# A change to a kernel

A Trainium2 kernel in raw Bass. Each change is traced through the code before it is run; then its result is given, and at the end why.

## The inputs

From the reference program:

~~~python
D_MODEL = 1024
BATCH = 1
SEQ = 512
DEPTH = 2
ATT_HEADS = 8
ATT_KV_HEADS = 2
HEAD_DIM = 64
WINDOW = 128
ROT_DIM = HEAD_DIM // 4
ROPE_THETA = 500000.0
SGU_GROUPS = 8
SGU_GROUP_DIM = 64
CHUNK = 128
CONV_WIDTH = 3
CONV_DIM = D_MODEL
D_FF = 2816
PLE_DIM = 256
N_EVEN = (DEPTH + 1) // 2
N_ODD = DEPTH // 2
ALPHA = (2 * DEPTH) ** 0.25
BETA = (8 * DEPTH) ** -0.25
LN_EPS = 1e-5
Q_W = ATT_HEADS * HEAD_DIM
KV_W = ATT_KV_HEADS * HEAD_DIM
SGU_W = SGU_GROUPS * SGU_GROUP_DIM
AB_IN = Q_W + 2 * KV_W + 2 * SGU_W
AB_OUT = Q_W + SGU_W
kernel_name = "hybrid_gmlp_swa_shortconv_deepnorm"
_drawn_inputs = setup_inputs
def setup_inputs(seed: int = 0) -> dict:
    key = jax.random.key(seed)
    ks = jax.random.split(key, 24)
    nrm = jax.random.normal
    f32 = jnp.float32
    x = nrm(ks[0], (BATCH, SEQ, D_MODEL), f32)
    p = nrm(ks[1], (DEPTH, BATCH, SEQ, PLE_DIM), f32)
    offset = jax.random.randint(ks[2], (BATCH, 1), 0, 4096, dtype=jnp.int32)
    positions = offset + jnp.arange(SEQ, dtype=jnp.int32)[None, :]
    ln_g = 1.0 + 0.02 * nrm(ks[3], (DEPTH, 3, D_MODEL), f32)
    ln_b = 0.02 * nrm(ks[4], (DEPTH, 3, D_MODEL), f32)
    ffn_w_gate = nrm(ks[5], (DEPTH, 2, D_MODEL, D_FF), f32) * D_MODEL ** -0.5
    ffn_w_up = nrm(ks[6], (DEPTH, 2, D_MODEL, D_FF), f32) * D_MODEL ** -0.5
    ffn_w_down = nrm(ks[7], (DEPTH, 2, D_FF, D_MODEL), f32) * (D_FF ** -0.5 * BETA)
    ab_w_in = nrm(ks[8], (N_EVEN, D_MODEL, AB_IN), f32) * D_MODEL ** -0.5
    ab_sinks = nrm(ks[9], (N_EVEN, ATT_HEADS), f32)
    sgu_ln_g = 1.0 + 0.02 * nrm(ks[10], (N_EVEN, SGU_W), f32)
    sgu_ln_b = 0.02 * nrm(ks[11], (N_EVEN, SGU_W), f32)
    sgu_w_s = nrm(ks[12], (N_EVEN, SGU_GROUPS, CHUNK, CHUNK), f32) * CHUNK ** -0.5
    sgu_b_s = 1.0 + 0.1 * nrm(ks[13], (N_EVEN, SGU_GROUPS, CHUNK), f32)
    ab_w_out = nrm(ks[14], (N_EVEN, AB_OUT, D_MODEL), f32) * (AB_OUT ** -0.5 * BETA)
    sc_w_in = nrm(ks[15], (N_ODD, D_MODEL, 3 * CONV_DIM), f32) * D_MODEL ** -0.5
    sc_conv_w = nrm(ks[16], (N_ODD, CONV_WIDTH, CONV_DIM), f32) * CONV_WIDTH ** -0.5
    sc_w_out = nrm(ks[17], (N_ODD, CONV_DIM, D_MODEL), f32) * (CONV_DIM ** -0.5 * BETA)
    ple_w_proj = nrm(ks[18], (DEPTH, PLE_DIM, D_MODEL), f32) * PLE_DIM ** -0.5
    ple_w_gate = nrm(ks[19], (DEPTH, D_MODEL, D_MODEL), f32) * D_MODEL ** -0.5
    return {"x": x, "p": p, "positions": positions, "ln_g": ln_g, "ln_b": ln_b,
            "ffn_w_gate": ffn_w_gate, "ffn_w_up": ffn_w_up, "ffn_w_down": ffn_w_down,
            "ab_w_in": ab_w_in, "ab_sinks": ab_sinks, "sgu_ln_g": sgu_ln_g, "sgu_ln_b": sgu_ln_b,
            "sgu_w_s": sgu_w_s, "sgu_b_s": sgu_b_s, "ab_w_out": ab_w_out,
            "sc_w_in": sc_w_in, "sc_conv_w": sc_conv_w, "sc_w_out": sc_w_out,
            "ple_w_proj": ple_w_proj, "ple_w_gate": ple_w_gate}
def setup_inputs(seed=0):
    import zlib
    import numpy as np
    out = dict(_drawn_inputs(seed))
    spreads = {}
    factors = {'ab_sinks': 8.0, 'sgu_ln_g': 8.0, 'sgu_ln_b': 8.0, 'sgu_b_s': 3.789}
    for name, (base, spread) in spreads.items():
        noise = np.random.default_rng([zlib.crc32(name.encode()), seed]).standard_normal(out[name].shape)
        drawn = base * np.exp(spread * noise) if base else spread * noise
        out[name] = __import__('jax').numpy.asarray(drawn.astype(out[name].dtype))
    for name, factor in factors.items():
        out[name] = (out[name] * factor).astype(out[name].dtype)
    return out
~~~

## The kernel

This version passes the check below. Parts that the changes do not touch are left out, as marked.

~~~python
from contextlib import ExitStack
import concourse.bass as bass
import numpy as np
from concourse import mybir
F32 = mybir.dt.float32
F32R = mybir.dt.float32r
I32 = mybir.dt.int32
ALU = mybir.AluOpType
ACT = mybir.ActivationFunctionType
AX = mybir.AxisListType
P = 128
T = 512
TH = T // 2
D = 1024
DT = D // P
# ... lines 16 to 20 left out
RING = 4
SLAB = 8 * P
HEADS, KV_HEADS, HEAD_DIM = 8, 2, 64
QT = HEADS * HEAD_DIM // P
BLOCKS = T // P
# ... lines 26 to 37 left out
def plan_slabs():
    first, aux_only, n = {}, set(), 0
    for layer in range(DEPTH):
# ... lines 41 to 57 left out
def split_two_pi():
    c1 = float(np.floor(TWO_PI * 2.0 ** 9) / 2.0 ** 9)
    rest = TWO_PI - c1
    scale = 2.0 ** (11 - np.floor(np.log2(rest)))
    c2 = float(np.floor(rest * scale) / scale)
    return c1, c2, float(TWO_PI - c1 - c2)
def build_program(nc, xT, pT, positions, ln_gb, w_up, w_down8, w_down6, w_mix0, w_mix1, w_ple,
                  sinks, sgu_gb, sgu_wT, sgu_b, conv_w, consts, outT):
    FIRST, AUX_ONLY, N_SLABS = plan_slabs()
    def uses(n):
        return sum(1 for m in range(n % RING, n, RING) if m not in AUX_ONLY)
    ctx = ExitStack()
    with ctx:
        def sb(name, shape, dt=F32):
            return ctx.enter_context(nc.sbuf_tensor(name, shape, dt))
        def sem(name):
            return ctx.enter_context(nc.semaphore(name))
# ... lines 75 to 77 left out
        xf = sb("xf", [P, DT * T])
# ... lines 79 to 83 left out
        sum_z, sum_q = sb("sum_z", [P, T]), sb("sum_q", [P, T])
        square = sb("square", [P, 2, T])
# ... lines 86 to 98 left out
        stats6 = sb("stats6", [P, BLOCKS, 6])
        stats2 = sb("stats2", [P, BLOCKS, 2])
# ... lines 101 to 103 left out
        scratch = sb("scratch", [P, 14080])
# ... lines 105 to 113 left out
        v_act = carve(BLOCKS * T)
# ... lines 115 to 125 left out
        bank = [ctx.enter_context(nc.psum_tensor(f"bank{b}", [P, T], F32)) for b in range(8)]
        loaded = [sem(f"loaded{s}") for s in range(RING)]
        const_loaded = sem("const_loaded")
        x_loaded = [sem(f"x_loaded{c}") for c in range(len(X_CHUNKS))]
        head_loaded = [[sem(f"head_loaded{c}_{s}") for s in range(HEAD)] for c in range(2)]
        head_hi, head_lo = sem("head_hi"), sem("head_lo")
        p_loaded = sem("p_loaded")
        hi_ready, lo_ready, slab_done = sem("hi_ready"), sem("lo_ready"), sem("slab_done")
        bank_read = [sem(f"bank_read{b}") for b in range(RING)]
        h_hi_ready, h_lo_ready = sem("h_hi_ready"), sem("h_lo_ready")
        x_hi_ready, x_lo_ready = sem("x_hi_ready"), sem("x_lo_ready")
        p_hi_ready, p_lo_ready = sem("p_hi_ready"), sem("p_lo_ready")
        const_ready = sem("const_ready")
        pool_chain, dve_chain, act_chain = sem("pool_chain"), sem("dve_chain"), sem("act_chain")
# ... lines 140 to 147 stand in the diff
        spread_ready, normed_ready, xf_ready = sem("spread_ready"), sem("normed_ready"), sem("xf_ready")
        ple_done, ple_read, mixed_in = sem("ple_done"), sem("ple_read"), sem("mixed_in")
        angle_ready, table_ready = sem("angle_ready"), sem("table_ready")
        rot_done, rot_ready = sem("rot_done"), sem("rot_ready")
        v_turned, vz_ready = sem("v_turned"), sem("vz_ready")
        scores_done, scores_read, max_ready, exp_ready = (
            sem("scores_done"), sem("scores_read"), sem("max_ready"), sem("exp_ready"))
        probs_ready, turned, probsT_ready, pv_done = (
            sem("probs_ready"), sem("turned"), sem("probsT_ready"), sem("pv_done"))
        gelu_v, v_var, v_std, v_scaled, v_normed = (
            sem("gelu_v"), sem("v_var"), sem("v_std"), sem("v_scaled"), sem("v_normed"))
        gelu_u, spatial_done, spatial_read, sgu_ready = (
            sem("gelu_u"), sem("spatial_done"), sem("spatial_read"), sem("sgu_ready"))
        conv_m = sem("conv_m")
        out_stored = sem("out_stored")
        def tile(buf, k):
            return buf[:, bass.ds(k * T, T)] if not isinstance(k, int) else buf[:, k * T:(k + 1) * T]
        H_BEFORE, count = {}, 0
        for layer in range(DEPTH):
# ... lines 167 to 175 left out
        WHOLE, FIRST_HALF, SECOND_HALF = None, 0, 1
        CHAIN = [5 * (norm // 3) + 2 * (norm % 3) for norm in range(3 * DEPTH)]
        def halved(layer, which):
            return 2 * layer + which
        def part_of(part, width=T):
# ... lines 181 to 192 left out
        def _(sp):
# ... lines 194 to 199 left out
            def load_x(c):
                d0, d1 = X_CHUNKS[c]
                sp.dma_start(xf[:, d0 * T:d1 * T], xT[:, d0:d1, :].rearrange("p d t -> p (d t)")).then_inc(x_loaded[c], 16)
# ... lines 203 to 303 left out
        def _(act):
# ... lines 305 to 311 left out
            for c, (k0, k1) in enumerate(PIECES):
                for j in range(HEAD):
                    act.wait_ge(head_loaded[c][j] if c < 2 else loaded[j], 16)
                    nc.scalar.activation(w_hi[:, j, k0 * P:k1 * P], raw[:, j, k0 * P:k1 * P],
                                         ACT.Copy).then_inc(head_hi if c < 2 else hi_ready, 1)
                split_chunk(c + 1)
            act.wait_ge(loaded[HEAD], 16)
            nc.scalar.activation(w_hi[:, HEAD, :], raw[:, HEAD, :], ACT.Copy).then_inc(hi_ready, 1)
# ... lines 320 to 327 left out
            def warm(func):
                nc.scalar.activation(warm_tile[:, 1:2], mean_col[:, 0:1], func)
            def refill(n, i=0):
                m = n + RING
                if m < N_SLABS:
                    act.wait_ge(loaded[m % RING], 16 * (m // RING + 1) + 16 * i)
                    nc.scalar.activation(w_hi[:, m % RING, :], raw[:, m % RING, :], ACT.Copy).then_inc(hi_ready, 1)
            act.wait_ge(const_ready, 5)
            warm(ACT.Silu)
            def up_pair(n, jj, hc, h_tile, i=0):
                b = n % RING
                act.wait_ge(slab_done, n + 1 + RING * i)
                nc.scalar.activation(gate[:, jj, :], bank[b][:, :], ACT.Silu).then_inc(bank_read[b], 1)
                refill(n, i)
                act.wait_ge(slab_done, n + 2 + RING * i)
                refill(n + 1, i)
                act.wait_ge(bank_read[(n + 1) % RING], uses(n + 1) + 1 + i)
                nc.scalar.activation(h_tile, inner[:, jj, :], ACT.Copy).then_inc(h_hi_ready, 1)
            def ffn(layer, half, o_hi):
                for g, ft in enumerate(FT_GROUPS):
# ... lines 348 to 351 left out
                    if g < 2:
                        n = FIRST["down", layer, half, g]
                        with act.Fori(0, DT // RING) as i:
                            for j in range(RING):
                                act.wait_ge(slab_done, n + j + 1 + RING * i)
# ... lines 357 to 362 left out
                    if half == 1 and g == 0:
                        act.wait_ge(p_loaded, 16 * (layer + 1))
                        nc.scalar.activation(p_hi[:, :], p_raw, ACT.Copy).then_inc(p_hi_ready, 1)
            def final_products(norm, n0, part):
                warm(ACT.Sqrt)
                for d in range(DT):
# ... lines 369 to 372 left out
                    act.wait_ge(bank_read[n % RING], uses(n) + 1)
                    nc.scalar.activation(square[:, d % 2, cols], tile(xf, d)[:, cols],
                                         ACT.Square).then_inc(square_ready, 1)
                    if d < DT - 1:
                        refill(n)
            def deviation(norm, part, scale):
                c = CHAIN[norm] + (part or 0)
                cols = part_of(part, BLOCKS)
                act.wait_ge(var_ready, c + 1)
                nc.scalar.activation(small[:, 8:12][:, cols], small[:, 4:8][:, cols], ACT.Sqrt,
                                     bias=eps[:, scale:scale + 1]).then_inc(std_ready, 1)
            def gain_and_bias(norm, d, hi, part, signals):
                c, g0 = norm * DT + d, 3 * DEPTH * DT
                for dst, signal in ((tile_part(hi, d, part), signals[0]), (tile_part(xf, d, part), signals[1])):
                    nc.scalar.activation(dst, temp[:, d % 2, part_of(part)], ACT.Identity, scale=gb[:, c:c + 1],
                                         bias=gb[:, g0 + c:g0 + c + 1]).then_inc(signal, 1)
# ... lines 389 to 394 stand in the diff
                    act.wait_ge(normed_ready, norm * DT + d + 1)
                    gain_and_bias(norm, d, hi, WHOLE, (x_hi_ready, xf_ready))
                    extra(d)
            def normalise_halves(layer, which, scale, hi, next_func, n7):
                norm, hn = 3 * layer + which, halved(layer, which)
                deviation(norm, FIRST_HALF, scale)
                act.wait_ge(slab_done, n7 + 1)
                refill(n7)
                act.wait_ge(second_read, hn + 1)
                nc.scalar.activation(square[:, 1, TH:T], tile(xf, DT - 1)[:, TH:T],
                                     ACT.Square).then_inc(second_square, 1)
                for d in range(DT):
                    act.wait_ge(first_normed, hn * DT + d + 1)
# ... lines 408 to 414 left out
            def attention_mixer(o_hi):
                m0, h0 = FIRST["mix", 0], H_BEFORE["mix", 0]
                def take(n, dst, func=ACT.Copy):
                    act.wait_ge(slab_done, n + 1)
                    nc.scalar.activation(dst, bank[n % RING][:, :], func).then_inc(bank_read[n % RING], 1)
                def exps(u):
# ... lines 421 to 428 left out
                    nc.scalar.activation(sm[:, par, 8:10], sm[:, par, 4:6], ACT.Exp).then_inc(act_chain, 1)
                    act.wait_ge(act_chain, 3 * u + 3)
                    nc.scalar.activation(warm_tile[:, 2:3], mean_col[:, 0:1], ACT.Copy).then_inc(exp_ready, 1)
                def turned_out(u):
# ... lines 433 to 438 left out
                    nc.scalar.activation(dst, src, ACT.Copy).then_inc(probsT_ready, 1)
                def att_out(n):
                    act.wait_ge(pv_done, QT * (n + 1))
                    dst = o_hi[:, 0:QT * T].rearrange("p (j t) -> p j t", j=QT)[:, :, n * P:(n + 1) * P]
                    src = bank[7][:, :].rearrange("p (j t) -> p j t", j=QT)
                    nc.scalar.activation(dst, src, ACT.Copy).then_inc(h_hi_ready, 1)
                for j in range(QT):
                    take(m0 + j, tile(q, j))
                    refill(m0 + j)
                take(m0 + 4, square[:, 0, :])
                refill(m0 + 4)
                for w in range(STEPS):
                    n = m0 + 5 + w
                    if w == 0:
# ... lines 453 to 462 stand in the diff
                        act.wait_ge(slab_done, n + 1)
                        refill(n)
                    if w == 0:
                        act.wait_ge(v_turned, 1)
                        act.wait_ge(const_ready, 7)
                        vz4 = vz.rearrange("p (g n c) -> p g n c", g=2, n=BLOCKS)
                        src = bank[6][:, :].rearrange("p (n c) -> p n c", n=BLOCKS)
                        for g in range(2):
                            c = slice(g * HEAD_DIM, (g + 1) * HEAD_DIM)
                            nc.scalar.activation(vz4[:, g, :, c], src[:, :, c], ACT.Copy).then_inc(vz_ready, 1)
                    for u in (2 * w, 2 * w + 1):
                        if 2 <= u < UNITS + 2:
# ... lines 475 to 481 stand in the diff
                    if w >= 3 and w % 2 == 1:
                        att_out((w - 3) // 2)
                    if w == UNITS // 2:
                        for j in range(4):
                            act.wait_ge(bank_read[(m0 + 10 + j) % RING], uses(m0 + 10 + j) + 1)
                            nc.scalar.activation(tile(u_act, j), tile(u_act, j),
                                                 ACT.Gelu_apprx_tanh).then_inc(gelu_u, 1)
                for j in range(4):
                    act.wait_ge(sgu_ready, j + 1)
                    nc.scalar.activation(tile(o_hi, QT + j), inner[:, j % 2, :], ACT.Copy).then_inc(h_hi_ready, 1)
            def conv_mixer(o_hi):
                m0 = FIRST["mix", 1]
                def gate_and_z(n, i=0):
                    for jj in range(2):
                        g = n + 2 * jj
                        act.wait_ge(slab_done, g + 1 + RING * i)
                        act.wait_ge(bank_read[(g + 1) % RING], uses(g + 1) + i)
                        nc.scalar.activation(gate[:, jj, :], bank[g % RING][:, :],
                                             ACT.Copy).then_inc(bank_read[g % RING], 1)
                        refill(g, i)
                        act.wait_ge(slab_done, g + 2 + RING * i)
# ... lines 503 to 506 left out
                with act.Fori(0, DT // RING) as i:
                    for j in range(RING):
                        act.wait_ge(slab_done, n + j + 1 + RING * i)
                        refill(n + j, i)
                        act.wait_ge(bank_read[(n + j) % RING], uses(n + j) + 1 + i)
                        nc.scalar.activation(tile(o_hi, RING * i + j), inner[:, j % 2, :],
                                             ACT.Copy).then_inc(h_hi_ready, 1)
            def ple_step(layer):
                pp0 = FIRST["ple_proj", layer]
                def take(p):
                    if p % 4 == 3:
                        act.wait_ge(slab_done, pp0 + p // 4 + 1)
                    else:
                        act.wait_ge(ple_done, 6 * layer + 3 * (p // 4) + p % 4 + 1)
# ... lines 521 to 534 stand in the diff
                return after_last, extra
            def ple_gates(layer, o_hi):
                n0 = FIRST["ple_gate", layer]
                for d in range(DT):
                    n = n0 + d
                    act.wait_ge(slab_done, n + 1)
                    if d >= 2:
                        act.wait_ge(mixed_in, DT * layer + d - 1)
                    nc.scalar.activation(gate[:, d % 2, :], bank[n % RING][:, :],
                                         ACT.Sigmoid).then_inc(bank_read[n % RING], 1)
# ... lines 545 to 547 left out
                    if layer == 0:
                        act.wait_ge(mixed_in, DT * layer + d + 1)
                        nc.scalar.activation(tile(o_hi, d), tile(xf, d), ACT.Copy).then_inc(x_hi_ready, 1)
            for layer in range(DEPTH):
# ... lines 552 to 562 left out
                after_last, extra = ple_step(layer)
# ... lines 564 to 569 left out
        def _(dve):
            chain = [0]
            def link(ins):
                chain[0] += 1
                ins.then_inc(dve_chain, 1)
                dve.wait_ge(dve_chain, chain[0])
            def refill(n, i=0):
                m = n + RING
                if m < N_SLABS:
                    dve.wait_ge(hi_ready, m + 1 + RING * i)
                    nc.vector.tensor_tensor(w_lo[:, m % RING, :], raw[:, m % RING, :],
                                            w_hi[:, m % RING, :].bitcast(F32), ALU.subtract).then_inc(lo_ready, 1)
# ... lines 582 to 591 left out
            def up_pair(n, jj, hc, o_hi, o_lo, k, i=0):
                refill(n, i)
                dve.wait_ge(bank_read[n % RING], uses(n) + 1 + i)
                dve.wait_ge(slab_done, n + 2 + RING * i)
                b = (n + 1) % RING
                nc.vector.tensor_tensor(inner[:, jj, :], gate[:, jj, :], bank[b][:, :],
                                        ALU.mult).then_inc(bank_read[b], 1)
# ... lines 599 to 602 left out
            def add_into(z, product, first, scale):
                if first:
                    return nc.vector.scalar_tensor_tensor(out=z, in0=z, scalar=scale, in1=product,
                                                          op0=ALU.mult, op1=ALU.add)
                return nc.vector.tensor_tensor(z, z, product, ALU.add)
            def add_product(n, z, first, scale, i=0):
                b = n % RING
                dve.wait_ge(slab_done, n + 1 + RING * i)
                add_into(z, bank[b][:, :], first, scale).then_inc(bank_read[b], 1)
            def angles():
# ... lines 613 to 630 left out
                nc.vector.tensor_scalar(turns, turns, -1.0, float(np.pi / 2), ALU.mult, ALU.add).then_inc(angle_ready, 1)
# ... lines 632 to 649 left out
            def final_products(norm, n0, first, scale, part):
                for d in range(DT):
                    z = tile(xf, d)
                    if d == DT - 1 and part is FIRST_HALF:
                        dve.wait_ge(first_product, halved(norm // 3, norm % 3) + 1)
                        b = (n0 + d) % RING
                        add_into(z[:, 0:TH], bank[b][:, 0:TH], first, scale).then_inc(bank_read[b], 1)
# ... lines 657 to 659 left out
                    if 1 <= d < DT - 1:
                        dve.wait_ge(bank_read[(n0 + d) % RING], uses(n0 + d) + 1)
                        nc.vector.tensor_tensor(sum_z[:, :], tile(xf, 0) if d == 1 else sum_z[:, :], z,
                                                ALU.add).then_inc(sums_ready, 1)
                        dve.wait_ge(square_ready, DT * norm + d + 1)
                        nc.vector.tensor_tensor(sum_q[:, :], square[:, 0, :] if d == 1 else sum_q[:, :],
                                                square[:, d % 2, :], ALU.add).then_inc(sums_ready, 1)
# ... lines 667 to 679 left out
            def variance(norm, part):
                c = CHAIN[norm] + (part or 0)
                mean, mean2, var = (columns_of(first, part) for first in (16, 0, 4))
                dve.wait_ge(mean_ready, c + 1)
                if part is SECOND_HALF:
                    dve.wait_ge(meansq_ready, c + 1)
# ... lines 686 to 689 left out
                dve.wait_ge(meansq_ready, c + 1)
# ... lines 691 to 697 left out
            def norm_tile(norm, d, part, xf_signal, xf_count, signal):
# ... lines 699 to 702 left out
                if d >= 2:
                    dve.wait_ge(xf_signal, xf_count + d - 1)
                link(nc.vector.tensor_tensor(t, tile_part(xf, d, part), spread_bank(0, part), ALU.subtract))
                if d == 0:
                    dve.wait_ge(spread_ready, 2 * c + 2)
                nc.vector.tensor_tensor(t, t, spread_bank(1, part), ALU.mult).then_inc(signal, 1)
# ... lines 709 to 719 stand in the diff
            def normalise_halves(layer, which, n7, first, scale):
                norm, hn = 3 * layer + which, halved(layer, which)
# ... lines 722 to 731 stand in the diff
                for d in range(DT):
                    norm_tile(norm, d, SECOND_HALF, xf_ready, norm * DT, normed_ready)
                    if d == 2:
                        refill(n7)
            def attention_mixer(o_hi, o_lo):
                m0, h0 = FIRST["mix", 0], H_BEFORE["mix", 0]
                def rotate(r, src):
                    b = bank[4 + r % 2]
                    if r < QT:
                        dve.wait_ge(bank_read[(m0 + r) % RING], uses(m0 + r) + 1)
                    link(nc.vector.tensor_tensor(temp[:, 0, :], src, cos, ALU.mult))
                    dve.wait_ge(rot_done, r + 1)
                    link(nc.vector.tensor_tensor(temp[:, 1, :], b[:, :], sin, ALU.mult))
                    if r < QT:
                        nc.vector.tensor_tensor(src, temp[:, 0, :], temp[:, 1, :], ALU.add).then_inc(rot_ready, 1)
                        dve.wait_ge(rot_ready, r + 1)
                    else:
                        for g in range(2):
                            rows = slice(g * HEAD_DIM, (g + 1) * HEAD_DIM)
                            nc.vector.tensor_tensor(kz[rows, g * T:(g + 1) * T], temp[rows, 0, :],
                                                    temp[rows, 1, :], ALU.add).then_inc(rot_ready, 1)
                def mask_and_max(u):
# ... lines 754 to 758 left out
                    nc.vector.scalar_tensor_tensor(
                        out=view, in0=src, scalar=-HEAD_DIM ** -0.5,
                        in1=mask[:, lo:2 * P].unsqueeze(1).broadcast_to([P, 2, 2 * P - lo]),
                        op0=ALU.mult, op1=ALU.add).then_inc(scores_read, 1)
# ... lines 763 to 767 left out
                def normalise_probs(u):
# ... lines 769 to 773 left out
                    for g in range(2):
                        c = slice(g * 2 * P + lo, (g + 1) * 2 * P)
                        e = tile(probs, par)[:, c]
                        ins = nc.vector.tensor_scalar(e, e, sm[:, par, 10 + g:11 + g], None, ALU.mult)
                        if g == 0:
                            link(ins)
                    ins.then_inc(probs_ready, 1)
# ... lines 781 to 799 left out
                def spatial(j):
                    for cp in range(2):
                        dve.wait_ge(spatial_done, 2 * j + cp + 1)
                        for g in range(2):
                            rows = slice(g * HEAD_DIM, (g + 1) * HEAD_DIM)
                            src = bank[4 + cp][rows, :].rearrange("p (c k) -> p c k", c=2)[:, :, g * P:(g + 1) * P]
                            dst = temp[rows, j % 2, cp * 2 * P:(cp + 1) * 2 * P].rearrange("p (c k) -> p c k", c=2)
                            bias = spatial_bias[rows, j * P:(j + 1) * P].unsqueeze(1).broadcast_to([HEAD_DIM, 2, P])
                            nc.vector.tensor_tensor(dst, src, bias, ALU.add).then_inc(spatial_read, 1)
                    dve.wait_ge(spatial_read, 4 * j + 4)
                    dve.wait_ge(gelu_u, j + 1)
                    nc.vector.tensor_tensor(inner[:, j % 2, :], temp[:, j % 2, :], tile(u_act, j),
                                            ALU.mult).then_inc(sgu_ready, 1)
                def spatial_low(j):
                    dve.wait_ge(h_hi_ready, h0 + BLOCKS + j + 1)
# ... lines 815 to 843 stand in the diff
                        spatial(0)
                spatial(1)
                for j in range(4):
                    spatial_low(j)
                    if j + 2 < 4:
                        spatial(j + 2)
            def conv_mixer(o_hi, o_lo):
                m0, h0 = FIRST["mix", 1], H_BEFORE["mix", 1]
                for s in range(2):
                    link(nc.vector.memset(zpad[:, s * (T + 2):s * (T + 2) + 2], 0.0))
                base = chain[0]
                with dve.Fori(0, DT // 2) as i:
                    for jj in range(2):
# ... lines 857 to 859 left out
                        dve.wait_ge(bank_read[n % RING], uses(n) + 1 + i)
                        dve.wait_ge(slab_done, n + 2 + RING * i)
                        z0 = jj * (T + 2)
                        nc.vector.tensor_tensor(zpad[:, z0 + 2:z0 + 2 + T], gate[:, jj, :], bank[b][:, :],
                                                ALU.mult).then_inc(bank_read[b], 1)
                        refill(n + 1, i)
                        dve.wait_ge(bank_read[b], uses(n + 1) + 1 + i)
# ... lines 867 to 871 left out
                        for tap in range(3):
                            z = zpad[:, z0 + tap:z0 + tap + T]
                            wt = taps[:, jj, tap:tap + 1]
                            if tap == 0:
                                ins = nc.vector.tensor_scalar(y, z, wt, None, ALU.mult)
                            else:
                                ins = nc.vector.scalar_tensor_tensor(out=y, in0=z, scalar=wt, in1=y,
                                                                     op0=ALU.mult, op1=ALU.add)
                            ins.then_inc(dve_chain, 1)
# ... lines 881 to 883 left out
                with dve.Fori(0, DT // RING) as i:
                    for j in range(RING):
                        b = (n + j) % RING
                        k = RING * i + j
                        dve.wait_ge(slab_done, n + j + 1 + RING * i)
                        nc.vector.tensor_tensor(inner[:, j % 2, :], tile(conv_y, k), bank[b][:, :],
                                                ALU.mult).then_inc(bank_read[b], 1)
# ... lines 891 to 894 left out
            def ple_gates(layer):
                n0 = FIRST["ple_gate", layer]
                for d in range(DT):
                    n = n0 + d
                    dve.wait_ge(bank_read[n % RING], uses(n) + 1)
# ... lines 900 to 902 left out
                    nc.vector.tensor_tensor(tile(xf, d), tile(xf, d), temp[:, d % 2, :],
                                            ALU.add).then_inc(mixed_in, 1)
# ... lines 905 to 921 left out
        def _(pe):
# ... lines 923 to 927 left out
            def wait_slab(n, i=0):
                pe.wait_ge(lo_ready, n + 1 + RING * i)
                if uses(n) > 0:
                    pe.wait_ge(bank_read[n % RING], uses(n) + i)
            def slab(n, hi, lo, tiles=DT, i=0, ready=None, midway=None):
                wait_slab(n, i)
                for k in range(tiles):
                    if midway is not None and k == tiles - 2:
                        midway()
                    if ready is not None:
                        pe.wait_ge(h_lo_ready, ready(k))
                    last = three_passes(bank[n % RING][:, :], n % RING, slice(k * P, (k + 1) * P),
                                        tile(hi, k), tile(lo, k), k == 0, k == tiles - 1)
                last.then_inc(slab_done, 1)
            def slabs_by_tile(n, signals, ready, hi, lo, hooks={}, part=WHOLE):
# ... lines 943 to 946 left out
                for k in range(DT + 1):
# ... lines 948 to 962 left out
                    if k > 0:
                        pe.wait_ge(signals[1], ready(k - 1))
                        for m in range(n, n + HEAD):
                            s, c = m % RING, slice((k - 1) * P, k * P)
                            last = nc.tensor.matmul(bank[s][:, cols], w_hi[:, s, c], tile_part(lo, k - 1, part),
                                                    start=False, stop=(k == DT))
                            if k == DT and part is not FIRST_HALF:
                                last.then_inc(slab_done, 1)
            def slabs_by_half(layer, which, n, hi, lo):
                norm, refresh = 3 * layer + which, X_OF[layer, which]
                m = n + HEAD
                def filler(weights, x_part, part, k, start=False, stop=False):
# ... lines 975 to 983 stand in the diff
                        pe.wait_ge(bank_read[m % RING], uses(m))
                    if k > 0:
                        filler(w_hi, hi, FIRST_HALF, k - 1, start=(k == 1))
                    if k > 1:
                        filler(w_hi, lo, FIRST_HALF, k - 2)
                slabs_by_tile(n, (first_hi, first_lo), lambda k: DT * halved(layer, which) + k + 1, hi, lo,
                              {k: (lambda k=k: step(k)) for k in range(1, DT + 1)}, FIRST_HALF)
                filler(w_hi, lo, FIRST_HALF, DT - 1)
                slabs_by_tile(n, X_SPLIT, lambda k: DT * refresh + k + 1, hi, lo, {}, SECOND_HALF)
# ... lines 993 to 999 left out
                last.then_inc(slab_done, 1)
            def ffn(layer, half, refresh, x, o):
                for g, ft in enumerate(FT_GROUPS):
# ... lines 1003 to 1020 left out
                    with pe.Fori(0, DT // RING) as i:
                        for j in range(RING):
                            slab(n + j, *o, tiles=ft, i=i, ready=(lambda k: h + k + 1) if j == 0 else None)
            def add_statistics(src, which, part, start, stop):
                cols = part_of(part)
                for tb in range((cols.stop - cols.start) // P):
                    c = cols.start + tb * P
                    last = nc.tensor.matmul(statistics_bank(which, part)[:, tb:tb + 1], src[:, c:c + P],
                                            mean_col[:, 0:1], start=start and tb == 0, stop=stop,
                                            skip_group_check=True)
                return last
            def add_sums(norm, part):
# ... lines 1033 to 1051 stand in the diff
                                 start=True, stop=True).then_inc(spread_ready, 1)
            def keep_warm(count, n):
                pe.wait_ge(bank_read[n % RING], uses(n) + 1)
                for _ in range(count):
                    nc.tensor.matmul(bank[n % RING][:, :], warm_rhs[:, 0:P], warm_rhs[:, :], start=True, stop=True)
            def last_slab(norm, n7, hi, lo, tiles=DT):
                slab(n7, hi, lo, tiles=tiles, midway=lambda: add_sums(norm, WHOLE))
            def last_slab_halves(norm, n7, hi, lo, tiles=DT):
                wait_slab(n7)
                hooks = {(1, 1): lambda: add_sums(norm, FIRST_HALF),
                         (1, 2): lambda: finish_mean(norm, n7, FIRST_HALF),
                         (1, 3): lambda: finish_meansq(norm, FIRST_HALF),
                         (1, tiles - 1): lambda: spread(norm, 0, FIRST_HALF)}
                for part, b in ((FIRST_HALF, n7 % RING), (SECOND_HALF, 4)):
                    for k in range(tiles):
                        if (part, k) in hooks:
                            hooks[part, k]()
                        last = three_passes(bank[b][:, part_of(part)], n7 % RING, slice(k * P, (k + 1) * P),
# ... lines 1070 to 1079 stand in the diff
                (last_slab if part is WHOLE else last_slab_halves)(norm, n + DT - 1, hi, lo, tiles)
            def attention_mixer(x, o):
                m0, h0 = FIRST["mix", 0], H_BEFORE["mix", 0]
                vz4 = vz.rearrange("p (g n c) -> p g n c", g=2, n=BLOCKS)
                def rotate(r):
                    n = m0 + r
                    pe.wait_ge(bank_read[n % RING], uses(n) + 1)
                    if r >= 2:
                        pe.wait_ge(rot_ready, r - 1)
                    src = tile(q, r) if r < QT else square[:, 0, :]
                    nc.tensor.matmul(bank[4 + r % 2][:, :], rotT, src, start=True, stop=True).then_inc(rot_done, 1)
                def turn_v():
                    pe.wait_ge(bank_read[(m0 + 5) % RING], uses(m0 + 5) + 1)
                    for n in range(BLOCKS):
                        last = nc.tensor.transpose(bank[6][:, n * P:(n + 1) * P], gate[:, 0, n * P:(n + 1) * P], ident)
                    last.then_inc(v_turned, 1)
                def sgu_v_slab(r):
                    n = m0 + 6 + r
                    if r == 0:
                        for tb in range(BLOCKS):
                            pe.wait_ge(bank_read[(n + tb) % RING], uses(n + tb))
# ... lines 1101 to 1111 left out
                    last.then_inc(slab_done, 1)
                def scores(u):
                    n, j = u // QT, u % QT
                    if u == 0:
                        pe.wait_ge(rot_ready, QT + 2)
# ... lines 1117 to 1136 left out
                def weighted_values(u):
# ... lines 1138 to 1142 left out
                    for g, kb in parts:
                        c = slice((2 * g + kb) * P, (2 * g + kb + 1) * P)
                        last = nc.tensor.matmul(bank[7][:, j * P:(j + 1) * P], vz4[:, g, n - 1 + kb, :],
                                                tile(probsT, u % 2)[:, c], start=(g, kb) == parts[0],
                                                stop=(g, kb) == parts[-1])
                    last.then_inc(pv_done, 1)
                slabs_by_half(0, 0, m0, *x)
                rotate(0)
                rotate(1)
# ... lines 1152 to 1158 stand in the diff
                            pe.wait_ge(spatial_read, 4 * (j - 1) + 2 * cp + 2)
                        for cc in range(2):
                            c = 2 * cp + cc
                            last = nc.tensor.matmul(bank[4 + cp][:, cc * 2 * P:(cc + 1) * 2 * P],
                                                    v_act[:, c * T + j * P:c * T + (j + 1) * P],
                                                    spatial[:, 2 * j * P:(2 * j + 2) * P], start=True, stop=True)
                        last.then_inc(spatial_done, 1)
                for w in range(STEPS):
# ... lines 1167 to 1175 stand in the diff
                        if 2 <= u < UNITS + 2:
# ... lines 1177 to 1182 stand in the diff
                        spatial_product(0)
                spatial_product(1)
                spatial_product(2)
                n = FIRST["mix_out", 0]
                slabs_by_tile(n, H_SPLIT, lambda k: h0 + BLOCKS + max(0, k - QT + 1), *o,
                              {QT: lambda: spatial_product(3)})
                for d in range(3, DT - 1):
                    slab(n + d, *o)
# ... lines 1191 to 1199 left out
            def ple_products(layer, half_slab, p):
# ... lines 1201 to 1211 left out
                last.then_inc(slab_done if p == 3 else ple_done, 1)
# ... lines 1213 to 1255 left out
    for layer in range(DEPTH):
# ... lines 1257 to 1307 left out
~~~

## The check

Each version is built for the chip and then run in the instruction-level simulator with its race detector on. The run must end, and the outputs must be finite and agree with the reference within bounds. A version can fail by a data race, a semaphore race, a deadlock, NaN or inf, wrong values, a read of memory that it has not written, or a refusal by the build. The simulator fills memory that was never written with NaN and refuses most reads of bytes that still belong to an earlier tile.

## Change 1, to the kernel above

~~~diff
--- before.py
+++ after.py
@@ -140,8 +140,8 @@
         square_ready, sums_ready = sem("square_ready"), sem("sums_ready")
         mean_ready, meansq_ready = sem("mean_ready"), sem("meansq_ready")
         mean2_ready = sem("mean2_ready")
-        first_product, second_read, second_square = (
-            sem("first_product"), sem("second_read"), sem("second_square"))
+        first_product, second_read, second_square, second_sums = (
+            sem("first_product"), sem("second_read"), sem("second_square"), sem("second_sums"))
         first_normed, first_xf, first_hi, first_lo = (
             sem("first_normed"), sem("first_xf"), sem("first_hi"), sem("first_lo"))
         var_ready, std_ready, diag_ready = sem("var_ready"), sem("std_ready"), sem("diag_ready")
@@ -389,6 +389,7 @@
             def normalise(layer, which, scale, hi, next_func, extra):
                 norm = 3 * layer + which
                 deviation(norm, WHOLE, scale)
+                extra(-2)
                 warm(next_func)
                 extra(-1)
                 for d in range(DT):
@@ -453,10 +454,8 @@
                         take(n, gate[:, 0, :])
                     if w == 4:
                         act.wait_ge(slab_done, n + 1)
-                        for tb in range(BLOCKS):
-                            b = (m0 + 6 + tb) % RING
-                            nc.scalar.activation(tile(v_act, tb), bank[b][:, :],
-                                                 ACT.Gelu_apprx_tanh).then_inc(bank_read[b], 1)
+                        b = (m0 + 6) % RING
+                        nc.scalar.activation(tile(v_act, 0), bank[b][:, :], ACT.Copy).then_inc(bank_read[b], 1)
                     if 5 <= w < 9:
                         take(n, tile(u_act, w - 5))
                     if w < 9:
@@ -475,7 +474,15 @@
                             turned_out(u - 2)
                         if u < UNITS:
                             exps(u)
-                    if w == 6:
+                    if w == 4:
+                        act.wait_ge(bank_read[(m0 + 6) % RING], uses(m0 + 6) + 1)
+                        nc.scalar.activation(tile(v_act, 0), tile(v_act, 0), ACT.Gelu_apprx_tanh).then_inc(gelu_v, 1)
+                        for tb in range(1, BLOCKS):
+                            b = (m0 + 6 + tb) % RING
+                            nc.scalar.activation(tile(v_act, tb), bank[b][:, :],
+                                                 ACT.Gelu_apprx_tanh).then_inc(bank_read[b], 1)
+                        warm(ACT.Exp)
+                    if w == 5:
                         act.wait_ge(v_var, 1)
                         nc.scalar.activation(sgu_std[:, :], stats2[:, :, 1], ACT.Sqrt,
                                              bias=eps[:, 0:1]).then_inc(v_std, 1)
@@ -521,14 +528,15 @@
                     nc.scalar.activation(tile(ple, p), bank[4 + p % 2][:, :], ACT.Copy).then_inc(ple_read, 1)
                 def after_last():
                     take(0)
-                    take(1)
                 def extra(d):
+                    if d == -2:
+                        take(1)
                     if d == -1:
                         take(2)
                         take(3)
                     if 0 <= d < 4:
                         take(4 + d)
-                    if d == 1:
+                    if d == 0:
                         refill(pp0)
                     if d == 4:
                         refill(pp0 + 1)
@@ -709,11 +717,11 @@
             def normalise(layer, which, n7):
                 norm = 3 * layer + which
                 variance(norm, WHOLE)
+                refill(n7)
                 inverse_deviation(norm, WHOLE)
                 for d in range(DT):
                     norm_tile(norm, d, WHOLE, xf_ready, norm * DT, normed_ready)
                     if d == 2:
-                        refill(n7)
                         refill(n7 + 1)
                     if d == 4:
                         refill(n7 + 2)
@@ -722,10 +730,17 @@
                 variance(norm, FIRST_HALF)
                 inverse_deviation(norm, FIRST_HALF)
                 dve.wait_ge(slab_done, n7 + 1)
-                add_into(tile(xf, DT - 1)[:, TH:T], bank[4][:, TH:T], first, scale).then_inc(second_read, 1)
+                z7 = tile(xf, DT - 1)[:, TH:T]
+                add_into(z7, bank[4][:, TH:T], first, scale).then_inc(second_read, 1)
                 for d in range(DT):
                     norm_tile(norm, d, FIRST_HALF, first_xf, hn * DT, first_normed)
-                    if d == 1:
+                    if d == 0:
+                        dve.wait_ge(second_read, hn + 1)
+                        nc.vector.tensor_tensor(sum_z[:, TH:T], sum_z[:, TH:T], z7, ALU.add).then_inc(second_sums, 1)
+                        dve.wait_ge(second_square, hn + 1)
+                        nc.vector.tensor_tensor(sum_q[:, TH:T], sum_q[:, TH:T], square[:, 1, TH:T],
+                                                ALU.add).then_inc(second_sums, 1)
+                    if d == 2:
                         variance(norm, SECOND_HALF)
                     if d == 4:
                         inverse_deviation(norm, SECOND_HALF)
@@ -815,29 +830,31 @@
                     nc.vector.tensor_tensor(tile(o_lo, QT + j), inner[:, j % 2, :], tile(o_hi, QT + j).bitcast(F32),
                                             ALU.subtract).then_inc(h_lo_ready, 1)
                 for w in range(STEPS):
-                    if w < 9:
-                        refill(m0 + 5 + w)
-                    if w == 7:
+                    if w == 5:
+                        dve.wait_ge(gelu_v, 1)
+                        for tb in range(BLOCKS):
+                            if tb > 0:
+                                b = (m0 + 6 + tb) % RING
+                                dve.wait_ge(bank_read[b], uses(m0 + 6 + tb) + 1)
+                            link(nc.vector.bn_stats(stats6[:, tb, :], tile(v_act, tb)))
+                            ins = nc.vector.bn_aggr(stats2[:, tb, :], stats6[:, tb, :])
+                            if tb < BLOCKS - 1:
+                                link(ins)
+                        ins.then_inc(v_var, 1)
+                    if w == 6:
                         dve.wait_ge(v_std, 1)
                         link(nc.vector.reciprocal(sgu_rstd[:, :], sgu_std[:, :]))
                         for tb in range(BLOCKS):
                             v = tile(v_act, tb)
                             nc.vector.tensor_scalar(v, v, stats2[:, tb, 0:1], sgu_rstd[:, tb:tb + 1],
                                                     ALU.subtract, ALU.mult).then_inc(v_scaled, 1)
+                    if w < 9:
+                        refill(m0 + 5 + w)
                     if w < UNITS // 2:
                         mask_and_max(2 * w)
                         mask_and_max(2 * w + 1)
                         normalise_probs(2 * w)
                         normalise_probs(2 * w + 1)
-                    if w == 5:
-                        for tb in range(BLOCKS):
-                            b = (m0 + 6 + tb) % RING
-                            dve.wait_ge(bank_read[b], uses(m0 + 6 + tb) + 1)
-                            link(nc.vector.bn_stats(stats6[:, tb, :], tile(v_act, tb)))
-                            ins = nc.vector.bn_aggr(stats2[:, tb, :], stats6[:, tb, :])
-                            if tb < BLOCKS - 1:
-                                link(ins)
-                        ins.then_inc(v_var, 1)
                     if w >= 3 and w % 2 == 1:
                         att_out((w - 3) // 2)
                     if w == UNITS // 2:
@@ -975,9 +992,11 @@
                     return nc.tensor.matmul(bank[m % RING][:, part_of(part)], weights[:, m % RING, k * P:(k + 1) * P],
                                             tile_part(x_part, k, part), start=start, stop=stop)
                 def step(k):
-                    if k == 4:
+                    if k == 2:
+                        second_statistics(layer, which)
+                    if k == 5:
                         spread(norm, 0, SECOND_HALF)
-                    if k == 6:
+                    if k == 7:
                         spread(norm, 1, SECOND_HALF)
                     if k == 1:
                         pe.wait_ge(hi_ready, m + 1)
@@ -1033,19 +1052,18 @@
                 pe.wait_ge(const_ready, 5)
                 pe.wait_ge(sums_ready, 12 * norm + 12)
                 add_statistics(sum_z[:, :], 0, part, True, False)
-                add_statistics(sum_q[:, :], 1, part, part is not SECOND_HALF, False)
+                add_statistics(sum_q[:, :], 1, part, True, False)
             def finish_mean(norm, n7, part):
-                if part is SECOND_HALF:
-                    pe.wait_ge(second_read, halved(norm // 3, norm % 3) + 1)
-                else:
-                    pe.wait_ge(bank_read[n7 % RING], uses(n7) + 1)
+                pe.wait_ge(bank_read[n7 % RING], uses(n7) + 1)
                 add_statistics(tile(xf, DT - 1), 0, part, False, True).then_inc(mean_ready, 1)
             def finish_meansq(norm, part):
-                if part is SECOND_HALF:
-                    pe.wait_ge(second_square, halved(norm // 3, norm % 3) + 1)
-                else:
-                    pe.wait_ge(square_ready, DT * (norm + 1))
+                pe.wait_ge(square_ready, DT * (norm + 1))
                 add_statistics(square[:, 1, :], 1, part, False, True).then_inc(meansq_ready, 1)
+            def second_statistics(layer, which):
+                pe.wait_ge(second_sums, 2 * halved(layer, which) + 1)
+                add_statistics(sum_z[:, :], 0, SECOND_HALF, True, True).then_inc(mean_ready, 1)
+                pe.wait_ge(second_sums, 2 * halved(layer, which) + 2)
+                add_statistics(sum_q[:, :], 1, SECOND_HALF, True, True).then_inc(meansq_ready, 1)
             def spread(norm, which, part=WHOLE):
                 pe.wait_ge(diag_ready, 2 * (CHAIN[norm] + (part or 0)) + which + 1)
                 nc.tensor.matmul(spread_bank(which, part), ones[:, :], square[:, which, part_of(part)],
@@ -1070,10 +1088,7 @@
                                             tile_part(hi, k, part), tile_part(lo, k, part), k == 0, k == tiles - 1)
                     last.then_inc(first_product if part == FIRST_HALF else slab_done, 1)
                 spread(norm, 1, FIRST_HALF)
-                add_sums(norm, SECOND_HALF)
-                finish_mean(norm, n7, SECOND_HALF)
-                finish_meansq(norm, SECOND_HALF)
-                keep_warm(2, n7 - 1)
+                keep_warm(4, n7 - 1)
             def final_slabs(norm, n, hi, lo, tiles, ready, part):
                 for j in range(DT - 1):
                     slab(n + j, hi, lo, tiles=tiles, ready=ready if j == 0 else None)
@@ -1152,7 +1167,6 @@
                 slab(m0 + 4, *x)
                 rotate(2)
                 rotate(3)
-                rotate(4)
                 def spatial_product(j):
                     for cp in range(2):
                         if j > 0:
@@ -1167,9 +1181,7 @@
                     if 1 <= w < 5:
                         sgu_v_slab(w - 1)
                     elif w < 9:
-                        slab(m0 + 5 + w, *x)
-                    if w == 0:
-                        turn_v()
+                        slab(m0 + 5 + w, *x, midway=(lambda: rotate(QT)) if w == 0 else None)
                     for u in (2 * w, 2 * w + 1):
                         if u < UNITS:
                             scores(u)
@@ -1177,6 +1189,8 @@
                             turn_probs(u - 2)
                         if u >= 4:
                             weighted_values(u - 4)
+                    if w == 0:
+                        turn_v()
                     if w == UNITS // 2:
                         pe.wait_ge(v_normed, BLOCKS)
                         pe.wait_ge(scores_read, UNITS)
~~~

### Trace

1. The diff, hunk by hunk.
 - New semaphore `second_sums`.
 - ACT `normalise`: `extra(-2)` after `deviation`. In `ple_step`, `take(1)` moves there from `after_last`, and `refill(pp0)` moves from d=1 to d=0.
 - ACT attention, w=4: tile 0 of `v_act` is copied out of its bank, then gelu'd in place with `gelu_v`; tiles 1–3 are gelu'd out of their banks after the exps; then `warm(ACT.Exp)`. The `v_std` square root moves from w=6 to w=5.
 - DVE `normalise`: `refill(n7)` moves ahead of `inverse_deviation`.
 - DVE `normalise_halves`: second-half adds into `sum_z`, `sum_q`; `variance(SECOND_HALF)` moves from d=1 to d=2.
 - DVE attention: bn_stats goes to the head of w=5, the scaling from w=7 to w=6, the refill after both.
 - PE `step`: `second_statistics` at k=2; the second-half spreads go to k=5 and 7.
 - PE: the second-half branches leave `add_sums`, `finish_mean`, `finish_meansq`; `keep_warm` goes from 2 to 4.
 - PE attention: `rotate(4)` becomes the midway of slab m0+5; `turn_v` follows scores(0) and scores(1).

2. Second-half sums, data. Does `sum_z[:, TH:T]` hold tiles 0..6 when z7 is added? `final_products` adds at d=1..6, two increments per trip, 12 per norm. DVE passed `variance(norm, FIRST_HALF)`, which waits `mean_ready`; PE made that after `pe.wait_ge(sums_ready, 12 * norm + 12)`. The earlier DVE writes have therefore landed. `z7` is this engine's own write; the Trainium skill warns that the DVE's drain does not make such a read safe, but `dve.wait_ge(second_read, hn + 1)` does. `square[:, 1, TH:T]` is ACT's, and `dve.wait_ge(second_square, hn + 1)` covers it. The sums now hold all eight tiles, and PE multiplies each once by `mean_col`. The values agree with the old split sum.

3. WAR on the sums. `add_sums(norm, FIRST_HALF)` reads columns 0..TH only; the new writes touch TH..T. The next norm overwrites `sum_z` after PE's second-half read: `variance(SECOND_HALF)` waits both `mean_ready` and `meansq_ready` at c+1, and both follow `second_statistics`. The diagonal written later into `square[:, 1, TH:T]` also comes after that chain. Closed.

4. PSUM flags. The old `part is not SECOND_HALF` suggests that both second-half statistics share a bank. Now both use start=True. With TH=256 each has tb=0,1: the tb=0 matmul clears the bank's bits and writes its column; tb=1 finds its bit clear and overwrites. The sum_q start clears the sum_z columns' bits but, by the Trainium skill's PSUM page, only bits and not data; no further matmul adds to those columns, so they stay right. Could DVE read the bank after `mean_ready` while PE writes the sum_q part? `if part is SECOND_HALF: dve.wait_ge(meansq_ready, c + 1)` stands before the reads. As for placement, these statistics were already produced beside live first-half spreads and before DVE's d=1 read; the new time is later and follows `second_read`, so bank 4's reader is finished too.

5. Deadlock around step(2)? PE needs `second_sums` = 2·hn+1 and 2·hn+2. DVE issues them after first-half tile 0, which needs both first-half spreads, issued before `keep_warm`. ACT's second Square stands before its `first_normed` loop. DVE's next blocks are norm_tile(1), then norm_tile(2) (needs `first_xf` of tile 0), and only then `variance(SECOND_HALF)`. Even if the hook sat behind the wait for hi tile 2, norm_tile(2) precedes the variance on DVE. ACT's second-half `deviation` is in omitted lines, so the place where ACT stops for `var_ready` is not visible. DVE takes the result at d=4, after norm_tile(4), which needs ACT's tile 2; a deviation after ACT's tile 2 would close, one placed at tile 1 could bind. That remains a residual risk. The spreads at k=5 and 7 are later than before; DVE's inverse at d=4 does not need PE's k=5.

6. `refill(n7)` ahead of the inverse deviation: does ACT supply `hi_ready` without needing that inverse? ACT's `normalise` and `extra` contain only refills of pp0 and pp0+1, matching DVE's n7+1 and n7+2. ACT's refill(n7) is not among them. It cannot follow ACT's `normalise`, since DVE formerly demanded it at d=2, before six more tiles. It is therefore before `normalise`, and DVE can receive it. The earlier place closes.

7. `take(1)` after `deviation`. `deviation` waits for DVE's variance, hence for PE's statistics. A cycle would need PE to hold the statistics behind a product that needs the read of product 1. Banks alternate `4 + p % 2`, so that would be product 3. PE's order is omitted; formerly take(2) already stood after `deviation`. Nothing printed makes a cycle. `refill(pp0)` at d=0 follows `take(3)`, which waits `slab_done` pp0+1, so the slot is free.

8. Attention, ACT w=4. n=m0+9; `slab_done` ≥ m0+10 covers all four accumulating banks. The Copy fills tile 0. The in-place gelu waits `bank_read[(m0+6)%RING]` ≥ uses+1, the Copy's own increment, so the read follows the write. Tiles 1–3 increment their banks. PE's w=5 slab m0+10 uses bank (m0+6)%4 and waits for its read; m0+11..13 wait for the other three. Each bank gets exactly one increment, as before.

9. DVE w=5 waits `gelu_v` 1 for tile 0, rather than `bank_read`, which would only show the Copy; tiles 1–3 wait `bank_read`. Cycle? ACT w=4 exps(8), exps(9) need DVE w=4 maxima, which precede. ACT w=5 needs slab m0+10, whose lo comes from DVE refill(m0+6) at w=1, then exps(10), exps(11) from DVE w=5 after `v_var`. ACT then meets `v_var` and gives `v_std`; DVE w=6 waits it. No circle. bn_stats and the first three bn_aggr are linked; the last is covered through `v_var` to `v_std`. The reciprocal is linked before the scaling. Four `v_scaled` increments remain.

10. `rotate(4)`: slab(m0+5) needs lo_ready m0+6, from DVE refill(m0+1). Could that stand behind DVE's rotate(4)? The DVE calls are omitted; the loop begins at refill(m0+5), and slab(m0+4), ahead of PE's rotate(2), already forced refill(m0) ahead of DVE's rotate(2), so interleaving is implied but not printed. Within the slab at k=6 bank 4 differs from ring bank (m0+5)%4. `rot_ready` ≥ 3 frees bank 4 from rotate(2). scores(0) waits `rot_ready` QT+2=6.

11. `turn_v` after the scores: scores(0) and scores(1) need the rotations, not `vz`. ACT copies `gate` before waiting `v_turned`; DVE's maxima for u=0,1 need no ACT result. turn_probs begins at w=1, after. No cycle.

12. `keep_warm(4, n7-1)` only repeats matmuls into a drained bank; the wait is unchanged. `warm(ACT.Exp)` writes the same unused column as other warms.

13. Weighing: no printed line fails. The riskiest new access is the DVE add of z7 and the square into the sums with PE's later read, closed by the `second_read`, `second_square` and `second_sums` waits. The remaining risk is a cycle in omitted lines (ACT's second deviation, DVE's rotate calls). The forecast is that the version passes.

Verdict before the run: it passes the check (chance of passing: 82 in 100).

### Result

The version passed the check.

## Why change 1 passed

A near version failed with a data race:

~~~text
RaceCondition: Single-core race (core 0)
READ(scratch) without proper synchronization with prior op WRITE(scratch) which is Activation instruction #260, but this READ is only synchronized with Activation instructions through #259.
Prior Instruction I-2401 : ACT Activation out=[dt.float32@scratch_set+7680:[[14080, 128], [1, 512]]] in=[dt.float32@bank1_set:[[512, 128], [1, 512]], 0, 1, 0] func=ActivationFunctionType.Gelu_apprx_tanh  update:S[bank_read1]++1
Current Instruction I-4690 : DVE BNStats wait:S[bank_read1]>=20 out=[dt.float32@stats6_set+18:[[24, 128], [1, 6]]] in=[dt.float32@scratch_set+7680:[[14080, 128], [1, 512]]]  update:S[dve_chain]++1
~~~

From that version to this one:

~~~diff
--- before.py
+++ after.py
@@ -454,5 +454,7 @@
                         take(n, gate[:, 0, :])
                     if w == 4:
-                        take(n, tile(v_act, 0))
+                        act.wait_ge(slab_done, n + 1)
+                        b = (m0 + 6) % RING
+                        nc.scalar.activation(tile(v_act, 0), bank[b][:, :], ACT.Copy).then_inc(bank_read[b], 1)
                     if 5 <= w < 9:
                         take(n, tile(u_act, w - 5))
@@ -474,5 +476,5 @@
                             exps(u)
                     if w == 4:
-                        act.wait_ge(bank_read[n % RING], uses(n) + 1)
+                        act.wait_ge(bank_read[(m0 + 6) % RING], uses(m0 + 6) + 1)
                         nc.scalar.activation(tile(v_act, 0), tile(v_act, 0), ACT.Gelu_apprx_tanh).then_inc(gelu_v, 1)
                         for tb in range(1, BLOCKS):
~~~

The easiest place to break was the split at ACT w=4. There n is m0+9, while v tile 0 lies in the bank of m0+6: `sgu_v_slab` fills four banks and tile tb is taken from `(m0 + 6 + tb) % RING`. This version copies with `b = (m0 + 6) % RING` and increments that bank's semaphore, so tiles 1 to 3 each supply the only increment for their own bank, after their gelu.

The near version had `take(n, tile(v_act, 0))`, which reads and counts the bank of m0+9, tile 3's. DVE's wait for tile 3, `bank_read1>=20` in the message, was therefore met by the Copy, while the gelu into tile 3 came later. The message fits: `stats6_set+18` is tb=3 at six columns per tile, the write is the Gelu from bank 1, #260, and tile 2's wait orders DVE only through #259 (likely tile 2's gelu).

The rule comes from code and message: a counting wait names a write only if no earlier increment can fill the count. The near version also gave tile 0 tile 3's sums and left the bank of m0+6 one read short, so slab m0+10 would likely stall (not run).

On a chip. No chip run of this version is shown, and a pass in the simulator leaves that open.

The trace in hindsight. The forecast was right. Step 8 decided it: the Copy's bank is (m0+6)%RING and each bank gets exactly one increment; step 9 adds that tile 0 needs `gelu_v`, as `bank_read` shows only the Copy. Step 13 ranked another access as the riskiest, but the near version broke at step 8's place.

Step 6 is false in "before six more tiles": after d=2, tiles 3 to 7 remain, which is five. Its conclusion stands.

Steps 5, 7 and 10 rested on omitted lines: ACT's second deviation, PE's order of products and DVE's rotate calls. Step 4's remark on bank placement also rested on lines not printed. The pass settles that none of these deadlocks or races in the simulator.

To carry over. When one copy out of a group of accumulated PSUM banks is split off from a loop, check that its bank index is that tile's own and not the loop's current slab, and that each bank's read semaphore gets one increment, from the write that its waiter needs.
